# A change to a kernel

A Trainium2 kernel in Tile. Each change is traced through the code before it is run; then its result is given, and at the end why.

## The inputs

From the reference program:

~~~python
D_MODEL = 1024
BATCH = 1
SEQ = 1024
DEPTH = 1
GRID_W = 64
D_MIX = D_MODEL
D_CONV = D_MIX // 2
D_ATTN = D_MIX - D_CONV
HEAD_DIM = 64
N_HEADS = D_ATTN // HEAD_DIM
CONV_WIDTH = 31
NA_ROWS = 8
NA_COLS = 16
D_FF = -(-8 * D_MODEL // (3 * 256)) * 256
D_IN = 2 * D_CONV + 3 * D_ATTN
EPS = 1e-6
kernel_name = "hybrid_conformer_conv_neighbourhood_attn_block"
_drawn_inputs = setup_inputs
def setup_inputs(seed: int = 0) -> dict:
    key = jax.random.key(seed)
    ks = jax.random.split(key, 16)
    f32 = jnp.float32
    n = lambda k, shape, s: (jax.random.normal(k, shape, f32) * s).astype(f32)
    return {
        "x": n(ks[0], (BATCH, SEQ, D_MODEL), 1.0),
        "norm1_g": 1.0 + n(ks[1], (DEPTH, D_MODEL), 0.02),
        "w_in": n(ks[2], (DEPTH, D_MODEL, D_IN), D_MODEL ** -0.5),
        "q_norm_g": 1.0 + n(ks[3], (DEPTH, HEAD_DIM), 0.02),
        "k_norm_g": 1.0 + n(ks[4], (DEPTH, HEAD_DIM), 0.02),
        "rpb": n(ks[5], (DEPTH, N_HEADS, 2 * NA_ROWS - 1, 2 * NA_COLS - 1), 0.1),
        "dw_kernel": n(ks[6], (DEPTH, CONV_WIDTH, D_CONV), CONV_WIDTH ** -0.5),
        "dw_bias": n(ks[7], (DEPTH, D_CONV), 0.02),
        "conv_ln_g": 1.0 + n(ks[8], (DEPTH, D_CONV), 0.02),
        "conv_ln_b": n(ks[9], (DEPTH, D_CONV), 0.02),
        "w_out": n(ks[10], (DEPTH, D_MIX, D_MODEL), D_MIX ** -0.5),
        "norm2_g": 1.0 + n(ks[11], (DEPTH, D_MODEL), 0.02),
        "w_gate": n(ks[12], (DEPTH, D_MODEL, D_FF), D_MODEL ** -0.5),
        "w_up": n(ks[13], (DEPTH, D_MODEL, D_FF), D_MODEL ** -0.5),
        "w_down": n(ks[14], (DEPTH, D_FF, D_MODEL), D_FF ** -0.5),
    }
def setup_inputs(seed=0):
    import zlib
    import numpy as np
    out = dict(_drawn_inputs(seed))
    spreads = {}
    factors = {'norm1_g': 5.151,
     'q_norm_g': 8.0,
     'k_norm_g': 8.0,
     'rpb': 5.783,
     'dw_bias': 11.391,
     'conv_ln_g': 19.796,
     'conv_ln_b': 19.197,
     'norm2_g': 4.093}
    for name, (base, spread) in spreads.items():
        noise = np.random.default_rng([zlib.crc32(name.encode()), seed]).standard_normal(out[name].shape)
        drawn = base * np.exp(spread * noise) if base else spread * noise
        out[name] = __import__('jax').numpy.asarray(drawn.astype(out[name].dtype))
    for name, factor in factors.items():
        out[name] = (out[name] * factor).astype(out[name].dtype)
    return out
~~~

## The kernel

This version passes the check below. Parts that the changes do not touch are left out, as marked.

~~~python
import numpy as np
import concourse.bass as bass
import concourse.tile as tile
from concourse import bacc, bass_utils, mybir
F32 = mybir.dt.float32
F32R = mybir.dt.float32r
AF = mybir.ActivationFunctionType
OP = mybir.AluOpType
PSUM = bass.MemoryType.PSUM
P = 128
D = 1024
S = 1024
KB = D // P
DC = 512
NH = 8
HD = 64
CW = 31
FF = 2816
FB = FF // P
EPS = 1e-6
NEG = -1e30
GW = 64
AR = 12
SIDE = (16, 17, 18, 19, 20, 21, 22)
WIN = ((0, 24, 8), (8, 32, 0), (24, 32, 0), (40, 24, 0))
def layout(v):
# ... lines 27 to 29 left out
    qkv = w_in[:, 2 * DC:].reshape(4, 2, P, 3, 512).transpose(3, 0, 2, 1, 4)
    gu = np.stack([f["w_gate"], f["w_up"]]).reshape(2, KB, P, FB, P).transpose(3, 0, 2, 1, 4)
    wd = f["w_down"].reshape(FB, P, D)
    par = np.concatenate([
        f["norm1_g"].reshape(KB, P).T,
# ... lines 35 to 37 left out
        f["conv_ln_b"].reshape(4, P).T,
        np.concatenate([f["q_norm_g"]] * 2)[:, None],
        np.concatenate([f["k_norm_g"]] * 2)[:, None],
        f["norm2_g"].reshape(KB, P).T,
    ], axis=1)
    xt = f["x"].T.reshape(4, 2, P, 2, 512).transpose(3, 0, 2, 1, 4)
    out = {
# ... lines 45 to 49 left out
        "qkv": qkv.reshape(3, 4, P, 1024),
        "wo": f["w_out"],
        "gu": gu.reshape(FB, 2, P, KB * P),
        "wd": wd,
        "rpb": f["rpb"],
# ... lines 55 to 57 left out
def body(tc, a):
    from contextlib import ExitStack
    with ExitStack() as ctx:
        build(ctx, tc, a)
def build(ctx, tc, a):
    nc = tc.nc
    pe, act, dve, pool = nc.tensor, nc.scalar, nc.vector, nc.gpsimd
    sb = ctx.enter_context(tc.tile_pool(name="sb", bufs=1))
    ps = ctx.enter_context(tc.tile_pool(name="ps", bufs=1, space=PSUM))
    ctx.enter_context(tc.manual_schedule())
    dr = ctx.enter_context(tc.tile_pool(name="dr", bufs=1, space=bass.MemoryType.DRAM))
    def T(tag, shape, bufs, name, dt=F32):
        return sb.tile(shape, dt, tag=tag, bufs=bufs, name=name)
    def G(name, dt=F32):
        return T("G", [P, 1024], 21, name, dt)
    def R(name):
        return T("R", [P, 1024], 3, name)
    def H(name, dt=F32):
        return T("H", [P, 4096], 7, name, dt)
    def ST(name, dt=F32):
        return T("st", [P, 512], 5, name, dt)
    def SM(name, n=8):
        return T("sm", [P, 8], 16, name)[:, :n]
    def mm(name):
        return ps.tile([P, 512], F32, tag="mm", bufs=4, name=name)
    def tp(name):
        return ps.tile([P, 512], F32, tag="tp", bufs=2, name=name)
    def cv(name):
        return ps.tile([P, 1024], F32, tag="cv", bufs=1, name=name)
    def split(hi, lo, src, sub=(pool,)):
        act.copy(hi, src)
        n = src.shape[-1] // len(sub)
        for i, eng in enumerate(sub):
            sl = slice(i * n, (i + 1) * n)
            eng.tensor_tensor(*[w[..., sl] for w in (lo, src, hi.bitcast(F32))], OP.subtract)
    def mac(acc, l, r, start, stop):
        (lh, ll), (rh, rl) = l, r
        pe.matmul(acc, lh, rh, start=start, stop=False, skip_group_check=True)
        pe.matmul(acc, lh, rl, start=False, stop=False, skip_group_check=True)
        pe.matmul(acc, ll, rh, start=False, stop=stop, skip_group_check=True)
    def lr(w):
        return w[:, :512], w[:, 512:]
    woven = []
    def weave():
        if woven:
            woven.pop(0)()
    def unravel():
        while woven:
            weave()
    chunks, raws = [], {}
    pos = [0, 0]
    def want(src, name, dst, sub=(pool,)):
        chunks.append((src, name, dst, sub))
    def issue():
        if pos[0] < len(chunks):
            src, name, _, _ = chunks[pos[0]]
            if pos[0] not in raws:
                raws[pos[0]] = R(name + "r")
            d = raws[pos[0]]
            if len(src.shape) == 3:
                d = d.rearrange("p (k m) -> p k m", k=src.shape[1])
            sl = slice(512 if name == "wk0" else 0, None)
            nc.sync.dma_start(d[:, sl], src[:, sl])
            pos[0] += 1
    def take(n=1, ahead=True):
        for _ in range(n):
            i = pos[1]
            while pos[0] <= i:
                issue()
            _, _, dst, sub = chunks[i]
            hi, lo = dst()
            split(hi, lo, raws.pop(i), sub)
            pos[1] += 1
            if ahead and pos[0] < i + 4:
                issue()
    def take_parts(jobs, n=4, sub=pool):
        i = pos[1]
        hi, lo = chunks[i][2]()
        w = 1024 // n
        def part(o):
            sl = slice(o, o + w)
            split(hi[:, sl], lo[:, sl], raws[i][:, sl], (sub,))
            if o + w == 1024:
                raws.pop(i)
                issue()
        pos[1] += 1
        jobs.extend(lambda o=o: part(o) for o in range(0, 1024, w))
    def g_pair(name, into):
        def dst():
            hl = (G(name + "h", F32R), G(name + "l", F32R))
            into.append(hl)
            return hl
        return dst
    def quad(name, into):
        held, n = [], [0]
        def dst():
            if not held:
                held.append(H(name, F32R))
            o = n[0] * 2048
            n[0] += 1
            hl = (held[0][:, o:o + 1024], held[0][:, o + 1024:o + 2048])
            into.append(hl)
            return hl
        return dst
# ... lines 162 to 164 left out
    for k2 in range(4):
        want(a["qkv"][1, k2], f"wk{k2}", wkq if k2 < 2 else g_pair(f"wk{k2}", wn[1]), (dve, pool))
    for c in range(4):
        for i in (1, 0):
            want(a["ag"][4 * i + c], f"ag{i}{c}", g_pair(f"ag{i}{c}", wag[i, c]))
    for n in (0, 2):
        for k2 in range(4):
            want(a["qkv"][n, k2], f"w{n}{k2}", w0q if n == 0 and k2 < 2 else g_pair(f"w{n}{k2}", wn[n]))
    wo, woq = {}, []
    def wo_dst(d, k0):
        def dst():
            if (d, k0 // 4) == (1, 1):
                if not woq:
                    woq.append(H(f"wo{d}{k0}", F32R))
                o = k0 % 4 * 1024
                hl = (woq[0][:, o:o + 1024], woq[0][:, o + 1024:o + 2048])
            else:
                hl = (G(f"wo{d}{k0}h", F32R), G(f"wo{d}{k0}l", F32R))
            for j in range(2):
                wo[d, k0 + j] = [w[:, j * 512:(j + 1) * 512] for w in hl]
            return hl
        return dst
    for d in range(2):
        for k0 in (4, 6, 0, 2):
            want(a["wo"][k0 * P:(k0 + 2) * P, d * 512:(d + 1) * 512].rearrange("(k p) m -> p k m", p=P),
                 f"wo{d}{k0}", wo_dst(d, k0), (pool,) * 4 if d == 0 and k0 < 4 else (pool,))
    hT = [[H(f"hT{h}{w}", F32R).rearrange("p (k s) -> p k s", s=512) for w in range(2)] for h in range(2)]
    x_t, xr = {}, {}
    FIRST, SECOND, ALL = slice(0, 256), slice(256, 512), slice(0, 512)
    def load_x(t):
        x_t[t] = G(f"x{t}")
        nc.sync.dma_start(x_t[t], a["x"][t * P:(t + 1) * P, :])
    def load_xt(h, kp, sl):
        if (h, kp) not in xr:
            xr[h, kp] = G(f"xt{h}{kp}").rearrange("p (k s) -> p k s", s=512)
        ks = slice(1, 2) if (h, kp, sl) == (0, 0, FIRST) else slice(0, 2)
        nc.sync.dma_start(xr[h, kp][:, ks, sl], a["xt"][h, kp][:, ks, sl])
    xr[0, 0] = G("xt00").rearrange("p (k s) -> p k s", s=512)
    raws[0] = R("wk0r")
    ones = ST("ones")[:, :P]
    ident = T("ident", [P, P], 1, "ident")
    par = T("par", [P, 154], 1, "par")
    one = T("one", [P, 1], 1, "one")
    xa = ST("xa")[:, :258]
    nc.sync.dma_start(xa, a["xa"])
    nc.scalar.dma_start(raws[0][:, :512], chunks[0][0][:, :512])
# ... lines 211 to 219 left out
    qg, kg, g2 = par[:, 144:145], par[:, 145:146], par[:, 146:154]
    eps = T("eps", [P, 1], 1, "eps")
    dve.memset(eps, EPS)
    dve.memset(one, 1.0)
    warm = SM("warm", 1)
    act.activation(warm, eps, AF.Sqrt)
    pool.memset(ones, 1.0)
    run_up = tp("up")
    for _ in range(9):
        pe.matmul(run_up[:, :P], ones, ones, start=True, stop=True)
    pool.affine_select(ident, ones, pattern=[[-1, P]], compare_op=OP.is_equal, fill=0.0,
                       base=0, channel_multiplier=1)
    qgs = T("qgs", [P, 1], 1, "qgs")
    t1 = [dr.tile([NH, 16, 15, ncol], F32, name=f"t1{ty}") for ty, ncol in enumerate((24, 32, 24))]
    tf = {(rh, ty): dr.tile([16, 8, NH, AR * t1[ty].shape[-1]], F32, name=f"tf{rh}{ty}")
          for rh in range(2) for ty in range(3)}
    def rstd_of(ss, scale, name):
        n = ss.shape[-1]
        sd = SM(name + "d", n)
        act.activation(sd, ss, AF.Sqrt, bias=eps, scale=scale)
        r = SM(name + "r", n)
        dve.reciprocal(r, sd)
        return r
    r1 = T("r1", [P, 8], 1, "r1")
    def h_split(h, k, sl):
        src, g = xr[h, k // 2][:, k % 2, sl], g1[:, k:k + 1]
        if (h, sl) == (0, FIRST) and k < 2:
            g = xa[:, 256 + k:257 + k]
            if k == 0:
                src = xa[:, :256]
        hi, lo = [w[:, k, sl] for w in hT[h]]
        act.activation(hi, src, AF.Copy, scale=g)
        dve.scalar_tensor_tensor(lo, src, g, hi.bitcast(F32), OP.mult, OP.subtract)
    def bn_sum(t, ss=None):
        st, mv = T("bn", [P, 2, 6], 2, f"sb{t}"), SM(f"sv{t}", 2)
        ss = SM(f"s1{t}", 1) if ss is None else ss
        for i in range(2):
            dve.bn_stats(st[:, i], x_t[t][:, i * 512:(i + 1) * 512])
        dve.bn_aggr(mv, st)
        dve.scalar_tensor_tensor(ss, mv[:, 0:1], mv[:, 0:1], mv[:, 1:2], OP.mult, OP.add)
        return ss, 1.0
    def sq_sum(t, ss=None):
        ss = SM(f"s1{t}", 1) if ss is None else ss
        act.activation(cv(f"j{t}"), x_t[t], AF.Square, accum_out=ss)
        return ss, 1.0 / D
    def stats1(t):
        root1(t, *(bn_sum if t % 2 else sq_sum)(t))
    def root1(t, ss, scale):
        n = ss.shape[-1]
        sd = SM(f"sd1{t}", n)
        act.activation(sd, ss, AF.Sqrt, bias=eps, scale=scale)
        dve.reciprocal(r1[:, t:t + n], sd)
    rb = []
    def r_rows(h):
        if not rb:
            rb.append(G("rb"))
        pt = tp(f"rb{h}")
        for i in range(4):
            pe.transpose(pt[:, i * P:(i + 1) * P], r1[:, 4 * h + i:4 * h + i + 1].to_broadcast([P, P]), ident)
        dve.tensor_copy(rb[0][:, h * 512:(h + 1) * 512], pt)
    def nat(n, t, bank=mm):
        z = bank(f"z{n}{t}")
        h, o = divmod(t * P, 512)
        for k in range(KB):
            mac(z, [q[:, k, o:o + P] for q in hT[h]],
                [q[:, (k % 2) * 512:(k % 2) * 512 + 512] for q in wn[n][k // 2]], k == 0, k == KB - 1)
            weave()
        return z
    u = []
    def span(t):
        lo, hi = max(0, 15 - t), min(S, S + 15 - t)
        return slice(lo, hi), slice(lo + t - 15, hi + t - 15)
# ... lines 292 to 329 left out
    def side():
        next(sides, None)
    conv = conv_taps()
    def pump(n):
        for _ in range(n):
            if not next(conv, False):
                return
# ... lines 337 to 350 left out
    def head_scale(n, t, z, sd):
        r = SM(f"r{n}{t}")
        dve.reciprocal(r, sd)
        zn = ST(f"zn{n}{t}")
        dve.scalar_tensor_tensor(zn.rearrange("p (h d) -> p h d", d=HD), z.rearrange("p (h d) -> p h d", d=HD),
                                 r1[:, t:t + 1], r[:, :, None].to_broadcast([P, NH, HD]), OP.mult, OP.mult)
        return zn
# ... lines 358 to 368 left out
    vd = dr.tile([S, 512], F32, name="vd")
    def value_out(t, z):
        vs = ST(f"vs{t}")
        act.activation(vs, z, AF.Copy, scale=r1[:, t:t + 1])
        nc.scalar.dma_start(vd[t * P:(t + 1) * P, :], vs)
    pend = []
    def step(post=None, n_taps=4):
        todo = pend[:]
        pend.clear()
# ... lines 378 to 385 left out
    def head_post(n, t, z, lag=7):
        def f(n_taps):
            sd = head_sq(n, t, z)
            pump(2 + {(1, 5): 3, (0, 1): 2}.get((n, t), 0))
            zn = head_scale(n, t, z, sd)
            pump(1)
            woven.extend([lambda: None] * lag)
            woven.append(lambda: head_T(n, t, zn))
        return f
    def glu_step(c, h, part, accs, extra=None):
        acc = accs[part] = mm(f"gl{c}{h}{part}")
        w = [q.rearrange("p (k m) -> p k m", m=P) for q in wag[1 - part, c][0]]
# ... lines 398 to 402 left out
        def gate(n_taps):
            sg = accs["sg"] = ST(f"sg{c}{h}")
            row = rb[0][:, h * 512:(h + 1) * 512]
            dve.tensor_tensor(sg, acc, row, OP.mult)
            act.activation(sg, sg, AF.Sigmoid)
            pump(2 if (c, h) == (1, 0) else 1)
            dve.tensor_tensor(sg, sg, row, OP.mult)
            pump(n_taps - 2)
        def val(n_taps):
            if h == 0:
                u.append([G(f"u{c}"), False])
            dve.tensor_tensor(u[c][0][:, h * 512:(h + 1) * 512], acc, accs["sg"], OP.mult)
            u[c][1] = h == 1
            pump(3)
# ... lines 417 to 421 left out
        def fill1(ty):
            n = 15 * t1[ty].shape[-1]
            nc.sync.dma_start(t1[ty].rearrange("h j u b -> (h j) (u b)"), neg[:, :n])
        def fill2(rh, ty):
            n = 3 * AR * t1[ty].shape[-1] if ty != 1 else 2 * AR * 32
            for o in range(0, NH * AR * t1[ty].shape[-1], n):
                w = min(n, NH * AR * t1[ty].shape[-1] - o)
                nc.sync.dma_start(tf[rh, ty].rearrange("j i h c -> (j i) (h c)")[:, o:o + w], neg[:, :w])
        def run(ty, j):
            b0, shift = ((max(j - 8, 0), 15), (j, 7), (min(j, 8), 7))[ty]
            o = b0 - j + shift
            nc.sync.dma_start(t1[ty][:, j, :, b0:b0 + 16], a["rpb"][:, :, o:o + 16])
        def rows_of(rh, ty, i):
            ncol = t1[ty].shape[-1]
            a0 = max(i - 4, 0) if rh == 0 else min(i, 4)
            u0 = a0 - i + (7 if rh == 0 else 3)
            nc.sync.dma_start(tf[rh, ty][:, i, :, a0 * ncol:(a0 + 8) * ncol],
                              t1[ty][:, :, u0:u0 + 8, :].rearrange("h j u b -> j h (u b)"))
# ... lines 440 to 448 left out
    def behind(n=6):
        for _ in range(n):
            if aside_dma:
                aside_dma.pop(0)()
    def project(n, t, post):
        z = nat(n, t)
        step(post(n, t, z))
    zs = [mm(f"z1{t}") for t in range(4)]
    def four(kp, js, ts):
        for j, t in ((j, t) for j in js for t in ts):
            k = 2 * kp + j
            mac(zs[t], [q[:, k, t * P:(t + 1) * P] for q in hT[0]],
                [q[:, j * 512:(j + 1) * 512] for q in wn[1][kp]], k == 0, k == KB - 1)
# ... lines 462 to 508 left out
        woven[at_] = lambda k=k: h_split(1, k, ALL)
# ... lines 510 to 565 left out
    at = []
# ... lines 567 to 589 left out
    def score_exp(i, hh):
        e = es[i][:, hh]
        act.activation(e, e, AF.Exp, bias=mx.pop((i, hh)), scale=-1.0, accum_out=sums[i][:, hh:hh + 1])
    def both(i, s):
        for hh in range(2):
            score_max(i, hh, s)
            score_exp(i, hh)
    def score_norm(i):
        rs = sums.pop(i)
        dve.reciprocal(rs, rs)
        for hh in range(2):
            pool.tensor_scalar(es[i][:, hh], es[i][:, hh], rs[:, hh:hh + 1], 1.0, op0=OP.mult, op1=OP.mult)
    def flip(i):
        s_, hp = divmod(i, 4)
        m = 4 * WIN[order[s_][1]][1]
        if i % 2 == 0:
            cvs[i] = cv(f"p{i}")
        pp[i] = lr(cvs[i]) if i % 2 == 0 else [mm(f"p{i}{hh}") for hh in range(2)]
        for hh, pt in enumerate(pp[i]):
            for g in range(3):
                pe.transpose(pt[:m, g * P:(g + 1) * P], es[i][:, hh, g * m:(g + 1) * m], ident)
    def flip_out(i, hh=None):
        m = 4 * WIN[order[i // 4][1]][1]
        w = et[i][:m, :, :384]
        pTs[i] = [w[:, h].rearrange("p (n q) -> p n q", q=P) for h in range(2)]
        if hh is None:
            dve.tensor_copy(w, cvs[i].rearrange("p (h n) -> p h n", h=2)[:m, :, :384])
        else:
            act.copy(w[:, hh], pp[i][hh][:m, :384])
# ... lines 619 to 628 left out
    def at_of(s_):
        rh, cb = order[s_]
        o = rh * 512 + cb * P
        return [w[:, :, o:o + P] for w in at]
    def evac_hi(s_):
        if not at:
            at.extend(H(f"at{w}", F32R).rearrange("p (k s) -> p k s", s=S) for w in range(2))
        act.copy(at_of(s_)[0], os_[s_])
    def evac_lo(s_):
        hi, lo = at_of(s_)
        dve.tensor_tensor(lo, os_[s_], hi.bitcast(F32), OP.subtract)
    def value(t):
        z = nat(2, t, mm if t < 6 else tp)
        step(lambda n_taps: (value_out(t, z), pump(n_taps)))
    jobs = []
    def load_window(cb):
        load_vw(cb, 0, 1)
        load_vw(cb, 2, 3)
# ... lines 647 to 668 left out
    def second():
        both(2, score_mm(2))
        score_norm(2)
# ... lines 672 to 678 left out
    xd = dr.tile([KB, P, S], F32, name="xd")
    cm, xT, acc = [], {}, {}
    OUTER, INNER = "outer", "inner"
    def cols(w, sel):
        if sel == OUTER:
            return w.rearrange("p (b q) -> p b q", b=4)[:, 0:4:3]
        return w[:, P:3 * P] if sel == INNER else w
    def proj(m, h, ks, sel=None, every=1):
        out = cols(acc[m, h], sel)
        for n, k in enumerate(ks):
            r = [cols((w[:, k] if k < 4 else w[:, k - 4])[:, h * 512:(h + 1) * 512], sel) for w in (cm if k < 4 else at)]
            mac(out, [w[:, m % 4 * P:m % 4 * P + P] for w in wo[m // 4, k]], r, k == 4 and sel != INNER, k == 3)
            if n % every == every - 1:
                weave()
    def conv_T(t):
        y = cv(f"y{t}")[:, :512] if t in (0, 3) else tp(f"y{t}")
        for c in range(4):
            pe.transpose(y[:, c * P:(c + 1) * P], u[c][0][:, t * P:(t + 1) * P], ident)
        return y
# ... lines 698 to 721 left out
    def conv_silu(h, c):
        y = tp(f"z{h}{c}")
        for i in range(4):
            pe.transpose(y[:, i * P:(i + 1) * P], xh[4 * h + i][:, c * P:(c + 1) * P], ident)
        act.activation(y, y, AF.Silu, bias=lnb[:, c:c + 1], scale=lng[:, c:c + 1])
        hi, lo = [w[:, c, h * 512:(h + 1) * 512].rearrange("p (b j i) -> p b j i", b=4, j=16) for w in cm]
        split(hi, lo, y.rearrange("p (i b j) -> p b j i", b=4, j=16), (dve,))
    xh = []
    def load_xT(m):
        xT[m] = G(f"xT{m}")
        nc.sync.dma_start(xT[m], a["xp"][m])
    def resid(m, h):
        w = xT[m][:, h * 512:(h + 1) * 512]
        dve.tensor_tensor(w, acc[m, h], w, OP.add)
        nc.sync.dma_start(xd[m][:, h * 512:(h + 1) * 512], w)
    def fill(m, *ks):
        if not acc:
            act.activation(warm, eps, AF.Sqrt)
        if (m, 0) not in acc:
            acc[m, 0] = mm(f"pj{m}0")
        proj(m, 0, ks, OUTER)
# ... lines 743 to 795 left out
    conv_stats(0, conv_T(0))
    woven.extend([lambda: (weigh(31), evac_hi(7), evac_lo(7)), lambda: conv_stats(1, conv_T(1)), lambda: None])
    for t in range(2, 8):
        woven.extend([lambda t=t: conv_stats(t, conv_T(t)), lambda: None])
    ATTN, CONV = (4, 5, 6, 7), (0, 1, 2, 3)
    take()
    for m in range(2):
        proj(m, 0, ATTN, INNER, 2)
    take()
    for m in range(2, 4):
        acc[m, 0] = mm(f"pj{m}0")
        proj(m, 0, ATTN)
    cc = cv("pj01")
    acc[0, 1], acc[1, 1] = cc[:, :512], cc[:, 512:]
    proj(0, 1, ATTN)
    act.activation(warm, eps, AF.Silu)
    conv_silu(0, 0)
    proj(1, 1, ATTN)
    for m in range(6):
        load_xT(m)
    later = [(0, c) for c in range(1, 4)] + [(1, c) for c in range(4)]
    woven.extend(lambda q=q: conv_silu(*q) for q in later)
    for h, ms_ in ((0, range(4)), (1, (0, 1))):
        for k in CONV:
            for m in ms_:
                proj(m, h, (k,), None, 1 + (m + 1) % 2)
        for m in ms_:
            resid(m, h)
        if h == 0:
            take(2)
    for m in range(6, 8):
        load_xT(m)
    take(2)
    ssum, rn, rows = {}, {}, {}
    def square(m, h, eng=pool):
        sq = ST(f"sq2{m}{h}")
        act.activation(sq, xT[m][:, h * 512:(h + 1) * 512], AF.Square)
        if h not in ssum:
            ssum[h] = sq
        else:
            eng.tensor_tensor(ssum[h], ssum[h], sq, OP.add)
    def token_sums(h):
        pt = tp(f"ss{h}")
        for t in range(4):
            pe.matmul(pt[:, t:t + 1], ssum[h][:, t * P:(t + 1) * P], one, start=True, stop=True)
        sd, rn[h] = SM(f"r2{h}d", 4), SM(f"r2{h}r", 4)
        act.activation(sd, pt[:, :4], AF.Sqrt, bias=eps, scale=1.0 / D)
        dve.reciprocal(rn[h], sd)
    def token_rows(h):
        rows[h] = tp(f"rw{h}")
        for t in range(4):
            pe.transpose(rows[h][:, t * P:(t + 1) * P], rn[h][:, t:t + 1].to_broadcast([P, P]), ident)
    def norm2(k, h):
        w = xT[k][:, h * 512:(h + 1) * 512]
        dve.scalar_tensor_tensor(w, w, g2[:, k:k + 1], rows[h], OP.mult, OP.mult)
    HK, QF = KB // 2, FB // 2
    raw_gu, top, tsum = {}, {}, {}
    def load_gu(i, j):
        if i < FB:
            raw_gu[i, j] = R(f"gu{i}{j}")
            nc.sync.dma_start(raw_gu[i, j], a["gu"][ms[i], j])
    def t_sums(i, ns):
        (b11, b21), (b12, b22) = lr(raw_gu[i, 0]), lr(raw_gu[i, 1])
        for n in ns:
            if n in (1, 3):
                tsum[i, n // 2] = G(f"ts{i}{n}")
            o = lr(tsum[i, (n - 1) // 2])[(n - 1) % 2]
            l, r = ((b12, b11), (b22, lr(tsum[i, 0])[0]), (b22, b12), (b21, lr(tsum[i, 0])[1]))[n - 1]
            dve.tensor_tensor(o, l, r, OP.subtract)
    ORDER = ("m1", "m6", "m7", "m2", "m5", "m4", "m3")
    ms = [m + h * QF for m in range(QF) for h in range(2)]
    products = [(i, p) for p in ("m1", "m2", "m7", "m4", "m6", "m5", "m3") for i in range(2)]
    PARTS = {"m1": {-7: ("P1", "P6"), -5: ("P2", "P5", "P7"), -3: ("P3", "P4")},
             "m2": {-1: ("P1", "P6"), 0: ("P2", "P5", "P7"), 2: ("P3", "P4")}}
    FIRST_I = {"m1": 4, "m2": 6}
    parted = lambda i, p: i >= FIRST_I.get(p, FB)
    products += [(i, p) for i in range(2, FB) for p in ORDER if not parted(i, p)]
    starts = {i: products.index((i, "m6")) for i in range(2, FB, 2)}
    parts_at = {}
    for i, n0 in starts.items():
        for m, at_ in PARTS.items():
            for o, g in at_.items() if parted(i, m) else ():
                parts_at.setdefault(n0 + o, []).append((m, i, g))
    LEAD = {"load": 2, "P1": -2, "P6": -2, "P7": -2, "P4": -1}
    tasks = [(n, ip) for n, ip in enumerate(products)]
    for n, gs in parts_at.items():
        for m, i, g in gs:
            tasks += [(n - LEAD[q] - 0.5, (m, i, q)) for q in (("load",) if "P1" in g else ()) + g if q in LEAD]
    tasks.sort(key=lambda w: w[0])
    quad, raw4, sum4 = {}, {}, {}
    def prep_part(m, i, p):
        j, o = (m, i), 512 * (m == "m2")
        if p == "load":
            raw4[j] = G(f"qr{i}{m}")
            for b in range(2):
                nc.sync.dma_start(raw4[j][:, b * 512:(b + 1) * 512], a["gu"][ms[i + b], 0][:, o:o + 512])
            return
        w = raw4[j]
        w11, w12, w21, w22 = [w[:, o:o + 256] for o in range(0, 1024, 256)]
        if p == "P1":
            quad[j, 0] = lr(G(f"qa{i}{m}", F32R))
            split(*quad[j, 0], w[:, :512], (pool,))
        elif p == "P6":
            sum4[j] = G(f"qs{i}{m}")
            s1, s2, s3, s4 = [sum4[j][:, o:o + 256] for o in range(0, 1024, 256)]
            for o, l, r, op in ((s1, w21, w22, OP.add), (s2, s1, w11, OP.subtract),
                                (s3, w11, w21, OP.subtract), (s4, w12, s2, OP.subtract)):
                dve.tensor_tensor(o, l, r, op)
            quad[j, 1] = lr(G(f"qb{i}{m}", F32R))
            split(*quad[j, 1], sum4[j][:, :512], (pool,))
        elif p == "P7":
            quad[j, 2] = lr(G(f"qc{i}{m}", F32R))
            split(*quad[j, 2], sum4[j][:, 512:], (pool,))
        else:
            t = ST(f"qd{i}{m}", F32R)
            quad[j, 3] = t[:, :256], t[:, 256:]
            split(*quad[j, 3], w22, (pool,))
    tok_raw, tok4, tmp4, pair_sl = {}, {}, {}, [None]
    def quarter_of(m, q):
        k, c = divmod(q, 2)
        k = 2 * k + HK * (m == "m2")
        return [w[:, k:k + 2, c * 256:c * 256 + 256] for w in h2]
    def tok_full(m, q):
        if (m, q // 2) not in tok_raw:
            tok_raw[m, q // 2] = G(f"qt{m}{q // 2}").rearrange("p (c k s) -> p c k s", c=2, s=256)
        hi, lo = quarter_of(m, q)
        pool.tensor_tensor(tok_raw[m, q // 2][:, q % 2], hi.bitcast(F32), lo.bitcast(F32), OP.add)
    def tok_sum(m, n):
        x11, x12, x21, x22 = [tok_raw[m, g][:, c] for g in range(2) for c in range(2)]
        o, l, r = {1: (x11, x12, x11), 3: (x12, x22, x12), 2: (x22, x22, x11), 4: (x21, x21, x22)}[n]
        dve.tensor_tensor(o, l, r, OP.subtract)
    def tok_split(m, n):
        g, c = {1: (0, 0), 2: (1, 1), 3: (0, 1), 4: (1, 0)}[n]
        if n == 4:
            tok4[m, n] = quarter_of(m, 1)
        else:
            t = G(f"qT{n}{m}", F32R).rearrange("p (w k s) -> p w k s", w=2, s=256)
            tok4[m, n] = [t[:, 0], t[:, 1]]
        split(*tok4[m, n], tok_raw[m, g][:, c], (pool,))
    TOK = {6: (tok_full, "m1", 0), 8: (tok_full, "m1", 3), 9: (tok_full, "m1", 2), 10: (tok_full, "m1", 1),
           11: (tok_sum, "m1", 1), 12: (tok_sum, "m1", 3), 15: (tok_sum, "m1", 2), 16: (tok_split, "m1", 2),
           17: (tok_sum, "m1", 4), 19: (tok_split, "m1", 1), 20: (tok_split, "m1", 3), 21: (tok_split, "m1", 4),
           22: (tok_full, "m2", 0), 23: (tok_full, "m2", 3), 25: (tok_full, "m2", 1), 27: (tok_full, "m2", 2),
           28: (tok_sum, "m2", 1), 30: (tok_sum, "m2", 3), 31: (tok_split, "m2", 3), 32: (tok_sum, "m2", 2),
           33: (tok_split, "m2", 1), 34: (tok_split, "m2", 2), 36: (tok_sum, "m2", 4), 37: (tok_split, "m2", 4)}
    def part(m, i, p):
        j = (m, i)
        if p == "P1":
            tmp4[j] = ST(f"qu{i}{m}"), {}
        t, banks = tmp4[j]
        w = {"P1": 0, "P2": 0, "P6": 1, "P5": 1, "P3": 1}.get(p, 2)
        if p in ("P1", "P6", "P7"):
            banks[w] = (tp if w == 2 else mm)(f"q{i}{w}{m}")
        acc = banks[w][:, :256]
        q, h = {"P1": (0, 0), "P2": (0, 1), "P5": (1, 0), "P6": (1, 1), "P7": (2, 0), "P3": (2, 1), "P4": (3, 0)}[p]
        l = [w[:, h * 256:h * 256 + 256] for w in quad[j, q]]
        n = {"P5": 1, "P6": 2, "P7": 3, "P4": 4}.get(p)
        r = tok4[m, n] if n else quarter_of(m, {"P1": 0, "P2": 2, "P3": 3}[p])
        for k in range(2):
            mac(acc, [w[:, k * P:(k + 1) * P] for w in l], [w[:, k] for w in r],
                k == 0 and p in ("P1", "P6", "P7"), k == 1)
        c1, u = t[:, :256], t[:, 256:]
        if p == "P2":
            if m == "m1":
                gt[i], gt[i + 1] = G(f"g{i}"), G(f"g{i + 1}")
            else:
                sl[i], sl[i + 1] = lr(cv(f"sl{i}"))
        to = gt if m == "m1" else sl
        o = {"P2": lambda: to[i][:, :256], "P3": lambda: to[i][:, 256:512], "P4": lambda: to[i + 1][:, :256],
             "P5": lambda: to[i + 1][:, 256:512], "P7": lambda: to[i + 1][:, 256:512], "P1": lambda: c1,
             "P6": lambda: u}[p]()
        r = gt[i + 1][:, 768:] if m == "m2" else o
        if p in ("P1", "P2"):
            act.copy(o, acc)
        else:
            dve.tensor_tensor(r if p == "P5" else o, acc, {"P4": u, "P7": r}.get(p, c1), OP.add)
        if m == "m2" and p in ("P3", "P4"):
            b = i + (p == "P4")
            dve.tensor_tensor(sl[b], sl[b], gt[b][:, :512], OP.add)
            act.activation(sl[b], sl[b], AF.Silu)
    def prep(n=1, upto=None):
        while tasks and (n > 0 if upto is None else tasks[0][0] <= upto):
            n -= 1
            job = tasks.pop(0)[1]
            if len(job) == 3:
                prep_part(*job)
                continue
            i, p = job
            if i > 1 and p == ("m6" if parted(i, "m1") else "m1"):
                t_sums(i, (1, 2))
            elif i > 1 and p == ("m7" if parted(i, "m1") else "m6"):
                t_sums(i, (3, 4))
            b = {"m1": (0, 0), "m2": (0, 1), "m3": (1, 1)}.get(p)
            m = {"m5": 0, "m6": 1, "m7": 2, "m4": 3}.get(p)
            src = lr(raw_gu[i, b[0]])[b[1]] if b else lr(tsum[i, m // 2])[m % 2]
            top[i, p] = lr(G(f"t{i}{p}", F32R))
            split(*top[i, p], src, (dve,) if i < 2 and p in ("m1", "m2", "m6", "m5") else (pool,))
            if (i, p) == (0, "m2"):
                load_gu(1, 1)
            if (i, p) == (1, "m7"):
                load_gu(2, 0)
            if (i, p) == (0, "m3"):
                load_gu(2, 1)
            if (i, p) == (1, "m3"):
                load_gu(3, 0)
            if i > 1 and p == ("m7" if parted(i, "m2") else "m2"):
                load_gu(i + 1, 1)
            if i > 1 and p == "m3":
                load_gu(i + 2, 0)
    sop = {}
    h2 = [H(f"h2{w}", F32R).rearrange("p (k s) -> p k s", s=512) for w in range(2)]
    def block(r, k):
        return xT[k % HK + HK * (r[1] == "2")][:, 512 * (r[0] == "2"):512 * (r[0] == "2") + 512]
    def left(n, k, sub=pool):
        if n not in sop:
            q = H(n, F32R).rearrange("p (w k s) -> p w k s", w=2, s=512)
            sop[n] = [[q[:, h, i] for i in range(HK)] for h in range(2)]
        o, l, r, op = {"S3": ("21", "11", "21", OP.subtract), "A22": ("22", "22", "22", None),
                       "S2": ("22", "22", "21", OP.subtract), "S1": ("11", "22", "11", OP.add),
                       "S4": ("12", "12", "22", OP.subtract)}[n]
        if op is not None:
            dve.tensor_tensor(block(o, k), block(l, k), block(r, k), op)
        split(sop[n][0][k], sop[n][1][k], block(o, k), (sub,))
    def h2_one(k):
        norm2(k, 0)
        split(h2[0][:, k], h2[1][:, k], xT[k][:, :512])
    for i, j in ((0, 0), (0, 1), (1, 0)):
        load_gu(i, j)
    units = [(m, 0) for m in range(4, 8)] + [(m, 1) for m in range(2, 8)]
    for m in range(4):
        square(m, 0)
    beside = {(2, 5): [lambda: token_sums(0)], (3, 1): [lambda: token_rows(0)],
              (4, 5): [lambda: t_sums(0, (1, 2))], (5, 5): [lambda: t_sums(0, (3, 4))],
              (7, 3): [lambda: t_sums(1, (1, 2))], (7, 5): [lambda: t_sums(1, (3, 4))]}
    for kb, at_ in enumerate(((3, 3), (3, 7), (4, 3), (4, 7), (5, 3), (5, 7), (6, 3), (6, 7))):
        beside.setdefault(at_, []).append(lambda kb=kb: h2_one(kb))
    for m, h in units:
        for n in range(KB):
            woven.append(lambda fs=beside.get((m, n), ()) if h else (): [f() for f in fs])
        acc[m, h] = mm(f"pj{m}{h}")
        proj(m, h, ATTN + CONV)
        unravel()
        resid(m, h)
        square(m, h, pool if (m, h) != (7, 1) else dve)
        if (m, h) == (4, 0):
            for t in range(2):
                square(t, 1)
        if h == 1 and m in (3, 4, 5, 6):
            prep()
    sop["A11"], sop["A12"] = ([[w[:, o + k] for k in range(HK)] for w in h2] for o in (0, HK))
    sd = dr.tile([QF, P, 7 * 512], F32, name="sd")
    LEFT = {"m1": "A11", "m2": "A12", "m3": "S4", "m4": "A22", "m5": "S1", "m6": "S2", "m7": "S3"}
    gt, bank, sl, u2, late = {}, {}, {}, {}, []
    def product(i, p):
        w = {"m1": "A", "m2": "A", "m7": "D", "m4": "D"}.get(p, "B")
        alone = p == "m2" and parted(i, "m1")
        first = p in ("m1", "m6", "m7") or alone
        if alone:
            if i % 2 == 0:
                pair_sl[0] = lr(cv(f"A{i}"))
            bank[i, w] = pair_sl[0][i % 2]
        elif first:
            bank[i, w] = (tp if w == "D" and i > 1 else mm)(f"{w}{i}")
        acc, (th, tl), s = bank[i, w], top.pop((i, p)), sop[LEFT[p]]
        for k in range(HK):
            mac(acc, [q[:, k * P:(k + 1) * P] for q in (th, tl)], [s[h][k] for h in range(2)],
                k == 0 and first, k == HK - 1)
            weave()
        return acc
    def gate2(i, acc):
        dve.tensor_tensor(acc, acc, u2[i], OP.add)
        act.activation(acc, acc, AF.Silu)
    def up2(i, r, acc):
        dve.tensor_tensor(r, acc, r, OP.mult)
        keep(i, 1, r)
    def evac(i, p, acc):
        if p == "m1":
            gt[i] = G(f"g{i}")
        l, r = lr(gt[i])
        if p == "m1":
            (act.copy if i else dve.tensor_copy)(l, acc)
        elif p == "m6":
            u2[i] = ST(f"u2{i}")
            dve.tensor_tensor(u2[i], acc, l, OP.add)
            if i < 2:
                gate2(i, bank[i, "D"])
        elif p == "m2":
            sl[i] = ST(f"sl{i}") if i < 2 else acc
            if parted(i, "m1"):
                dve.tensor_tensor(acc, acc, l, OP.add)
            act.activation(sl[i], acc, AF.Silu)
        elif p in ("m5", "m7"):
            dve.tensor_tensor(r, acc, l if p == "m7" else r, OP.add)
            if i < 2 and p == "m5":
                up2(i, r, bank[i, "D"])
        elif p == "m3":
            dve.tensor_tensor(l, acc, l, OP.add)
            dve.tensor_tensor(l, sl[i], l, OP.mult)
            keep(i, 0, l)
        elif i > 1:
            gate2(i, acc)
            late.append(lambda: up2(i, r, acc))
    kept = {}
    def keep(i, j, w):
# ... lines 1100 to 1105 left out
        if all((2 * k + hh, jj) in seen for hh in range(2) for jj in range(2)):
            g11, g21, g12, g22 = kept[0, 0], kept[0, 1], kept[1, 0], kept[1, 1]
            q = [G(f"sd{k}{n}") for n in range(2)]
            (s1, s2), (s3, s4) = lr(q[0]), lr(q[1])
            def f(n):
                o, x, y, op = ((s1, g21, g22, OP.add), (s2, s1, g11, OP.subtract),
                               (s3, g11, g21, OP.subtract), (s4, g12, s2, OP.subtract))[n]
                dve.tensor_tensor(o, x, y, op)
                if n in (1, 3):
                    nc.sync.dma_start(sd[k][:, n // 2 * 1024:n // 2 * 1024 + 1024], q[n // 2])
            extra.extend(lambda n=n: f(n) for n in range(4))
    seen, extra = set(), []
    SEQ = ("m1", "m2", "m6", "m5", "m7", "m3", "m4")
    COL = {"m1": 4, "m2": 5, "m6": 1, "m5": 0, "m7": 2, "m3": 3, "m4": 6}
    items = [(p, k) for p in SEQ for k in range(QF)]
    wd, sraw, blk, t2, ops, om = {}, {}, {}, {}, {}, {}
    def load_wd(k, h):
        if k not in wd:
            if k < 18:
                wd[k] = G(f"wd{k}")
            else:
                if k == 18:
                    om["wd"] = H("wdh")
                wd[k] = om["wd"][:, (k - 18) * 1024:(k - 17) * 1024]
        nc.sync.dma_start(wd[k][:, h * 512:(h + 1) * 512], a["wd"][k, :, h * 512:(h + 1) * 512])
    def load_item(n):
# ... lines 1132 to 1134 left out
        if n % 2 == 0:
            sraw[n // 2] = R(f"sr{n}")
        w = lr(sraw[n // 2])[n % 2]
        nc.sync.dma_start(w, sd[k][:, COL[p] * 512:(COL[p] + 1) * 512])
        if p == "m1":
            load_wd(k, 0)
        if p == "m2":
            load_wd(k + QF, 0)
            load_wd(k, 1)
        if p == "m6":
            load_wd(k + QF, 1)
    def t2_at(k):
        if 0 not in t2:
            t2[0] = H("t2")
        return (t2[0] if k < 8 else om["m1"])[:, k % 8 * 512:k % 8 * 512 + 512]
    def prep_item(n):
        if n >= len(items):
            return
        p, k = items[n]
        load_item(n + 4)
        if n % 2 == 0:
            blk[n // 2] = H(f"op{n}", F32R).rearrange("p (n w s) -> p n w s", n=2, s=512)
        q = blk[n // 2][:, n % 2]
        w1, w2 = wd[k], wd.get(k + QF)
        if p == "m2":
            dve.tensor_tensor(w1[:, :512], w1[:, 512:], w1[:, :512], OP.subtract)
        if p == "m6":
            dve.tensor_tensor(t2_at(k), w2[:, 512:], w1[:, :512], OP.subtract)
        if p == "m7":
            dve.tensor_tensor(w1[:, 512:], w2[:, 512:], w1[:, 512:], OP.subtract)
        if p == "m4":
            dve.tensor_tensor(w2[:, :512], w2[:, :512], t2_at(k), OP.subtract)
        src = {"m1": lambda: w1[:, :512], "m2": lambda: w2[:, :512], "m3": lambda: w2[:, 512:],
               "m4": lambda: w2[:, :512], "m5": lambda: w1[:, :512], "m7": lambda: w1[:, 512:],
               "m6": lambda: t2_at(k)}[p]()
        split(q[:, 0], q[:, 1], lr(sraw[n // 2])[n % 2], (dve,))
        split(q[:, 2], q[:, 3], src, (dve,))
        ops[n] = q
    n_prep = [0]
    def prep_items(n):
        for _ in range(n):
            prep_item(n_prep[0])
            n_prep[0] += 1
    after = {0: lambda: (token_sums(1), act.activation(warm, eps, AF.Silu)),
             1: lambda: [(norm2(k, 1), left("S3", k)) for k in range(HK)],
             2: lambda: [(norm2(k + HK, 1), left("A22", k)) for k in range(HK)],
             3: lambda: [left("S2", k, dve) for k in range(HK)],
             5: lambda: [left("S1", k) for k in range(HK)],
             7: lambda: [left("S4", k) for k in range(HK)]}
    for n, (i, p) in enumerate(products):
        if n == 1:
            woven.extend([lambda: None, lambda: token_rows(1)])
        pacc = product(i, p)
        evac(i, p, pacc)
        if n in after:
            after[n]()
        if late and p != "m4":
            late.pop(0)()
        due = extra and p in ("m2", "m5", "m7", "m6", "m3")[:5 if parted(i, "m2") else 4]
        if due and not parted(i, "m1"):
            extra.pop(0)()
        for m, i0, g in parts_at.get(n, ()):
            for q in g:
                part(m, i0, q)
        if n < 6:
            prep((1, 1, 1, 1, 1, 1)[n])
        else:
            prep(upto=n + 4)
        if due and parted(i, "m1"):
            extra.pop(0)()
        if n in TOK:
            TOK[n][0](*TOK[n][1:])
        if i == FB - 1 and p == "m7":
            for q in range(4):
                load_item(q)
        if i == FB - 1 and p in ("m5", "m4", "m3"):
            prep_items(1 + (p == "m5"))
    while late:
        late.pop(0)()
    while extra:
        extra.pop(0)()
    GA = [mm(f"A{t}d") for t in range(4)]
    GB = [tp("B0d"), tp("B1d"), *lr(cv("B2d"))]
    res = {}
    def load_res(p, t):
        tok, d = {"m2": (0, 0), "m3": (0, 1), "m4": (1, 0), "m7": (1, 1)}[p]
        res[p, t] = ST(f"res{p}{t}")
        nc.sync.dma_start(res[p, t], xd[4 * d + t][:, tok * 512:(tok + 1) * 512])
    def store(p, t, w, queue=None, o=0):
        tok, d = {"m2": (0, 0), "m3": (0, 1), "m4": (1, 0), "m7": (1, 1)}[p]
        o += tok * 512
        (queue or (nc.scalar if p == "m4" else nc.sync)).dma_start(a["out"][4 * d + t][:, o:o + w.shape[-1]], w)
    def quarter(w, o, t):
        return w[:, o + t * 512:o + t * 512 + 512]
    def finish(p, t):
        acc = (GA if p in ("m1", "m2", "m7", "m4") else GB)[t]
        if p == "m1":
            if t == 0:
                om["m1"] = H("om1")
            (dve.tensor_copy, act.copy)[t % 2](quarter(om["m1"], 2048, t), acc)
        elif p == "m2":
            dve.tensor_tensor(res[p, t], acc, res[p, t], OP.add)
            store(p, t, res[p, t])
        elif p == "m6":
            if t == 0:
                om["u"] = H("ou")
            dve.tensor_tensor(quarter(om["u"], 0, t), acc, quarter(om["m1"], 2048, t), OP.add)
        elif p == "m5":
            dve.tensor_tensor(quarter(om["u"], 2048, t), acc, quarter(om["m1"], 2048, t), OP.add)
        else:
            w = {"m7": quarter(om["u"], 2048, t), "m3": quarter(om["m1"], 2048, t), "m4": quarter(om["u"], 0, t)}[p]
            dve.tensor_tensor(w, acc, w, OP.add)
            if (p, t) != (SEQ[-1], 3):
                store(p, t, w)
    def add_res(p, t):
        w = {"m7": quarter(om["u"], 2048, t), "m3": quarter(om["m1"], 2048, t), "m4": quarter(om["u"], 0, t)}[p]
        pool.tensor_tensor(w, w, res[p, t], OP.add)
    def down(n, t):
        p, k = items[n]
        acc, q = (GA if p in ("m1", "m2", "m7", "m4") else GB)[t], ops[n]
        mac(acc, [q[:, 2 + h, t * P:(t + 1) * P] for h in range(2)], [q[:, h] for h in range(2)],
            k == 0 and p in ("m1", "m6", "m7"), k == QF - 1)
    for s, p in enumerate(SEQ):
        for k in range(QF - 2):
            n = s * QF + k
# ... lines 1260 to 1262 left out
            if p == "m2" and k < 4:
                load_res(p, k)
            for q, at_, k0 in (("m7", "m7", 0), ("m4", "m7", 4), ("m3", "m3", 0)):
                if p == at_ and 0 <= k - k0 < 4:
                    load_res(q, k - k0)
                if p == at_ and 0 <= k - k0 - 2 < 4:
                    add_res(q, k - k0 - 2)
# ... lines 1270 to 1282 left out
        acc, part_ = GB[half][:, :256], slice(half * 256, half * 256 + 256)
# ... lines 1284 to 1289 left out
def kernel(**inputs):
# ... lines 1291 to 1293 left out
    for k, v in arrays.items():
        ins[f"in_{k}"] = v
        aps[k] = nc.dram_tensor(f"in_{k}", v.shape, mybir.dt.from_np(v.dtype), kind="ExternalInput").ap()
    aps["out"] = nc.dram_tensor("out_0_dram", (KB, P, S), F32, kind="ExternalOutput").ap()
# ... lines 1298 to 1303 left out
~~~

## The check

Each version is built for the chip and then run in the instruction-level simulator with its race detector on. The run must end, and the outputs must be finite and agree with the reference within bounds. A version can fail by a data race, a semaphore race, a deadlock, NaN or inf, wrong values, a read of memory that it has not written, or a refusal by the build. The simulator fills memory that was never written with NaN and refuses most reads of bytes that still belong to an earlier tile. Tile gives a tile its slot at its first write; tiles of one tag take their slots in the order in which the code first writes them, while other ready work may be reordered; a deadlock over slots is found when the kernel is built.

## Change 1, to the kernel above

~~~diff
--- before.py
+++ after.py
@@ -71,13 +71,13 @@
     def G(name, dt=F32):
         return T("G", [P, 1024], 21, name, dt)
     def R(name):
-        return T("R", [P, 1024], 3, name)
+        return T("R", [P, 1024], 4, name)
     def H(name, dt=F32):
         return T("H", [P, 4096], 7, name, dt)
     def ST(name, dt=F32):
         return T("st", [P, 512], 5, name, dt)
     def SM(name, n=8):
-        return T("sm", [P, 8], 16, name)[:, :n]
+        return T("sm", [P, 8], 12, name)[:, :n]
     def mm(name):
         return ps.tile([P, 512], F32, tag="mm", bufs=4, name=name)
     def tp(name):
@@ -187,7 +187,7 @@
     for d in range(2):
         for k0 in (4, 6, 0, 2):
             want(a["wo"][k0 * P:(k0 + 2) * P, d * 512:(d + 1) * 512].rearrange("(k p) m -> p k m", p=P),
-                 f"wo{d}{k0}", wo_dst(d, k0), (pool,) * 4 if d == 0 and k0 < 4 else (pool,))
+                 f"wo{d}{k0}", wo_dst(d, k0), (pool,) * 4 if d == 0 and k0 < 4 else (dve,) if d == 1 else (pool,))
     hT = [[H(f"hT{h}{w}", F32R).rearrange("p (k s) -> p k s", s=512) for w in range(2)] for h in range(2)]
     x_t, xr = {}, {}
     FIRST, SECOND, ALL = slice(0, 256), slice(256, 512), slice(0, 512)
@@ -822,10 +822,9 @@
         for m in ms_:
             resid(m, h)
         if h == 0:
-            take(2)
+            take(4)
     for m in range(6, 8):
         load_xT(m)
-    take(2)
     ssum, rn, rows = {}, {}, {}
     def square(m, h, eng=pool):
         sq = ST(f"sq2{m}{h}")
@@ -864,12 +863,13 @@
             dve.tensor_tensor(o, l, r, OP.subtract)
     ORDER = ("m1", "m6", "m7", "m2", "m5", "m4", "m3")
     ms = [m + h * QF for m in range(QF) for h in range(2)]
-    products = [(i, p) for p in ("m1", "m2", "m7", "m4", "m6", "m5", "m3") for i in range(2)]
+    products = [(i, p) for i0 in (0, 2) for p in ("m1", "m2") for i in (i0, i0 + 1)]
+    products += [(i, p) for p in ("m7", "m4", "m6", "m5", "m3") for i in range(2)]
     PARTS = {"m1": {-7: ("P1", "P6"), -5: ("P2", "P5", "P7"), -3: ("P3", "P4")},
              "m2": {-1: ("P1", "P6"), 0: ("P2", "P5", "P7"), 2: ("P3", "P4")}}
     FIRST_I = {"m1": 4, "m2": 6}
     parted = lambda i, p: i >= FIRST_I.get(p, FB)
-    products += [(i, p) for i in range(2, FB) for p in ORDER if not parted(i, p)]
+    products += [(i, p) for i in range(2, FB) for p in ORDER if not parted(i, p) and (i > 3 or p not in ("m1", "m2"))]
     starts = {i: products.index((i, "m6")) for i in range(2, FB, 2)}
     parts_at = {}
     for i, n0 in starts.items():
@@ -877,7 +877,7 @@
             for o, g in at_.items() if parted(i, m) else ():
                 parts_at.setdefault(n0 + o, []).append((m, i, g))
     LEAD = {"load": 2, "P1": -2, "P6": -2, "P7": -2, "P4": -1}
-    tasks = [(n, ip) for n, ip in enumerate(products)]
+    tasks = [(n - 3 * ((n < 18) and ip[1] == "m3"), ip) for n, ip in enumerate(products)]
     for n, gs in parts_at.items():
         for m, i, g in gs:
             tasks += [(n - LEAD[q] - 0.5, (m, i, q)) for q in (("load",) if "P1" in g else ()) + g if q in LEAD]
@@ -932,8 +932,8 @@
             t = G(f"qT{n}{m}", F32R).rearrange("p (w k s) -> p w k s", w=2, s=256)
             tok4[m, n] = [t[:, 0], t[:, 1]]
         split(*tok4[m, n], tok_raw[m, g][:, c], (pool,))
-    TOK = {6: (tok_full, "m1", 0), 8: (tok_full, "m1", 3), 9: (tok_full, "m1", 2), 10: (tok_full, "m1", 1),
-           11: (tok_sum, "m1", 1), 12: (tok_sum, "m1", 3), 15: (tok_sum, "m1", 2), 16: (tok_split, "m1", 2),
+    TOK = {9: (tok_full, "m1", 0), 10: (tok_full, "m1", 3), 11: (tok_full, "m1", 2), 12: (tok_full, "m1", 1),
+           13: (tok_sum, "m1", 1), 14: (tok_sum, "m1", 3), 15: (tok_sum, "m1", 2), 16: (tok_split, "m1", 2),
            17: (tok_sum, "m1", 4), 19: (tok_split, "m1", 1), 20: (tok_split, "m1", 3), 21: (tok_split, "m1", 4),
            22: (tok_full, "m2", 0), 23: (tok_full, "m2", 3), 25: (tok_full, "m2", 1), 27: (tok_full, "m2", 2),
            28: (tok_sum, "m2", 1), 30: (tok_sum, "m2", 3), 31: (tok_split, "m2", 3), 32: (tok_sum, "m2", 2),
@@ -981,27 +981,17 @@
                 prep_part(*job)
                 continue
             i, p = job
-            if i > 1 and p == ("m6" if parted(i, "m1") else "m1"):
-                t_sums(i, (1, 2))
-            elif i > 1 and p == ("m7" if parted(i, "m1") else "m6"):
-                t_sums(i, (3, 4))
+            if i > 1 and p in ("m6", "m7"):
+                t_sums(i, (1, 2) if p == "m6" else (3, 4))
             b = {"m1": (0, 0), "m2": (0, 1), "m3": (1, 1)}.get(p)
             m = {"m5": 0, "m6": 1, "m7": 2, "m4": 3}.get(p)
             src = lr(raw_gu[i, b[0]])[b[1]] if b else lr(tsum[i, m // 2])[m % 2]
             top[i, p] = lr(G(f"t{i}{p}", F32R))
             split(*top[i, p], src, (dve,) if i < 2 and p in ("m1", "m2", "m6", "m5") else (pool,))
-            if (i, p) == (0, "m2"):
-                load_gu(1, 1)
-            if (i, p) == (1, "m7"):
-                load_gu(2, 0)
-            if (i, p) == (0, "m3"):
-                load_gu(2, 1)
-            if (i, p) == (1, "m3"):
-                load_gu(3, 0)
-            if i > 1 and p == ("m7" if parted(i, "m2") else "m2"):
-                load_gu(i + 1, 1)
-            if i > 1 and p == "m3":
+            if p == ("m7" if i in (2, 3) or parted(i, "m2") else "m2"):
                 load_gu(i + 2, 0)
+            if p == "m3":
+                load_gu(i + 2, 1)
     sop = {}
     h2 = [H(f"h2{w}", F32R).rearrange("p (k s) -> p k s", s=512) for w in range(2)]
     def block(r, k):
@@ -1019,14 +1009,14 @@
     def h2_one(k):
         norm2(k, 0)
         split(h2[0][:, k], h2[1][:, k], xT[k][:, :512])
-    for i, j in ((0, 0), (0, 1), (1, 0)):
+    for i, j in ((0, 0), (0, 1), (1, 0), (1, 1)):
         load_gu(i, j)
     units = [(m, 0) for m in range(4, 8)] + [(m, 1) for m in range(2, 8)]
     for m in range(4):
         square(m, 0)
     beside = {(2, 5): [lambda: token_sums(0)], (3, 1): [lambda: token_rows(0)],
               (4, 5): [lambda: t_sums(0, (1, 2))], (5, 5): [lambda: t_sums(0, (3, 4))],
-              (7, 3): [lambda: t_sums(1, (1, 2))], (7, 5): [lambda: t_sums(1, (3, 4))]}
+              (6, 4): [lambda: t_sums(1, (1, 2))], (6, 5): [lambda: t_sums(1, (3, 4))]}
     for kb, at_ in enumerate(((3, 3), (3, 7), (4, 3), (4, 7), (5, 3), (5, 7), (6, 3), (6, 7))):
         beside.setdefault(at_, []).append(lambda kb=kb: h2_one(kb))
     for m, h in units:
@@ -1045,7 +1035,7 @@
     sop["A11"], sop["A12"] = ([[w[:, o + k] for k in range(HK)] for w in h2] for o in (0, HK))
     sd = dr.tile([QF, P, 7 * 512], F32, name="sd")
     LEFT = {"m1": "A11", "m2": "A12", "m3": "S4", "m4": "A22", "m5": "S1", "m6": "S2", "m7": "S3"}
-    gt, bank, sl, u2, late = {}, {}, {}, {}, []
+    gt, bank, sl, u2, late, pair_b = {}, {}, {}, {}, [], []
     def product(i, p):
         w = {"m1": "A", "m2": "A", "m7": "D", "m4": "D"}.get(p, "B")
         alone = p == "m2" and parted(i, "m1")
@@ -1055,7 +1045,12 @@
                 pair_sl[0] = lr(cv(f"A{i}"))
             bank[i, w] = pair_sl[0][i % 2]
         elif first:
-            bank[i, w] = (tp if w == "D" and i > 1 else mm)(f"{w}{i}")
+            if w == "B" and i < 2:
+                if i == 0:
+                    pair_b.extend(lr(cv("B01")))
+                bank[i, w] = pair_b[i]
+            else:
+                bank[i, w] = (tp if w == "D" and i > 1 else mm)(f"{w}{i}")
         acc, (th, tl), s = bank[i, w], top.pop((i, p)), sop[LEFT[p]]
         for k in range(HK):
             mac(acc, [q[:, k * P:(k + 1) * P] for q in (th, tl)], [s[h][k] for h in range(2)],
@@ -1080,7 +1075,7 @@
             if i < 2:
                 gate2(i, bank[i, "D"])
         elif p == "m2":
-            sl[i] = ST(f"sl{i}") if i < 2 else acc
+            sl[i] = ST(f"sl{i}") if i < 4 else acc
             if parted(i, "m1"):
                 dve.tensor_tensor(acc, acc, l, OP.add)
             act.activation(sl[i], acc, AF.Silu)
@@ -1175,15 +1170,15 @@
         for _ in range(n):
             prep_item(n_prep[0])
             n_prep[0] += 1
-    after = {0: lambda: (token_sums(1), act.activation(warm, eps, AF.Silu)),
-             1: lambda: [(norm2(k, 1), left("S3", k)) for k in range(HK)],
-             2: lambda: [(norm2(k + HK, 1), left("A22", k)) for k in range(HK)],
-             3: lambda: [left("S2", k, dve) for k in range(HK)],
-             5: lambda: [left("S1", k) for k in range(HK)],
-             7: lambda: [left("S4", k) for k in range(HK)]}
+    after = {1: lambda: act.activation(warm, eps, AF.Silu),
+             2: lambda: [(norm2(k, 1), left("S3", k)) for k in range(HK)],
+             3: lambda: [(norm2(k + HK, 1), left("A22", k, dve)) for k in range(HK)],
+             4: lambda: [left("S2", k, dve) for k in range(HK)],
+             9: lambda: [left("S1", k) for k in range(HK)],
+             11: lambda: [left("S4", k) for k in range(HK)]}
     for n, (i, p) in enumerate(products):
-        if n == 1:
-            woven.extend([lambda: None, lambda: token_rows(1)])
+        if n in (1, 2):
+            woven.extend([lambda: None, lambda n=n: (token_sums, token_rows)[n - 1](1)])
         pacc = product(i, p)
         evac(i, p, pacc)
         if n in after:
@@ -1196,8 +1191,8 @@
         for m, i0, g in parts_at.get(n, ()):
             for q in g:
                 part(m, i0, q)
-        if n < 6:
-            prep((1, 1, 1, 1, 1, 1)[n])
+        if n < 8:
+            prep()
         else:
             prep(upto=n + 4)
         if due and parted(i, "m1"):
~~~

### Trace

1. Hunks in order.
- `R` goes from 3 to 4 bufs (4096 B each); `sm` from 16 to 12 bufs (32 B each).
- The `d == 1` output weights subtract on `dve` instead of `pool`.
- `take(2)` + `take(2)` becomes one `take(4)`.
- `products` moves m1 and m2 of i=2,3 ahead of m7 of i=0. The m3 task keys for n<18 drop by 3, and the `TOK` entries at 6..12 shift.
- `prep` gets new `t_sums` and `load_gu` conditions. A fourth `load_gu` is issued up front, and `t_sums(1)` moves into unit 6.
- m6, m5 and m3 of i<2 use a `cv` pair. `sl[2]` and `sl[3]` become `ST`.
- `after`, `token_sums(1)`, `token_rows(1)` and the first eight `prep` calls are rescheduled.

2. Space in SBUF, per partition: G 21×4096=86016, R 4×4096=16384, H 7×16384=114688, st 5×2048=10240, sm 12×32=384, which is 227712. Adding ident 512, par 640 padded, one/eps/qgs/r1 128 and bn 128 gives 229120. The Trainium skill gives 224 KiB active, 229376 B, so at most 256 B remain. It also names a 16 KiB descriptor scratch, but the earlier version already sums to 225152, above 208 KiB, so that reserve is evidently not taken here. Tags in left-out lines could still use these bytes. The total cannot be closed completely, and the printed part fits.

3. Can 12 `sm` slots deadlock? `warm` is held throughout. The printed users are `token_sums` (2 per half), `rstd_of`, `root1`, `bn_sum` and `head_scale`, each consumed within a few lines. `score_max`, `head_sq` and `conv_stats` are left out, so their peak stays unverified; the printed ones come nowhere near 12.

4. `take(4)`: which tiles are earlier? The d=1 chunks k0=4,6 go to `woq` (H); k0=0,2 take four G. Live G at that point: `wo` d=0 8, xT[0..5] 6, new 4 = 18; then xT[6], xT[7] give 20 of 21. Are the conv tiles gone? Eight `proj` calls with odd m each weave in the h=0 loop, and seven `conv_silu` jobs are queued, so they are consumed. The DVE subtract has SBUF operands and the raw chunks were split in order, so it is legal.

5. Product list: 0 (0,m1), 1 (1,m1), 2 (0,m2), 3 (1,m2), 4 (2,m1), 5 (3,m1), 6 (2,m2), 7 (3,m2), 8/9 m7, 10/11 m4, 12/13 m6, 14/15 m5, 16/17 m3, then 18..22 for i=2 (m6, m7, m5, m4, m3), 23..27 for i=3, and i=4 from 28. No product is lost or doubled, and `starts[4]` stays 28.

6. Task order is 0..13, then (0,m3), (0,m5), (1,m3), (1,m5), because the sort is stable on keys 13 and 14. Units (3..6, 1) run tasks 0..3; n=0..7 run 4..11; n=8 runs (0,m6); n=9 (1,m6), (0,m3); n=10 (0,m5), (1,m3); n=11 (1,m5); n=14 (2,m6). Every `top[i, p]` is made before its `top.pop`.

7. R slots. (0,0), (0,1), (1,0), (1,1) fill four. Task (0,m2) after unit (5,1) calls `load_gu(2, 0)`. Is (0,0) finished? `t_sums(0, (3, 4))` ran at (5,5), m1 after unit (3,1), and m2 just before the load, so yes. Task (1,m2) after unit (6,1) calls `load_gu(3, 0)`; the new places (6,4) and (6,5) put `t_sums(1)` before it, so (1,0) is finished. (0,m3) at n=9 then frees (0,1) for (2,1), and (1,m3) at n=10 frees (1,1) for (3,1). `t_sums(2, (1, 2))` runs at n=14, after (2,1) was requested. At i=2, m7 frees (2,0) for (4,0) and m3 frees (2,1) for (4,1). At i=4, m2 comes after both `t_sums` calls. From i=6, m7 does. Never more than four are live.

8. G slots through the early products. After unit (7,1): xT 8, tsum 4, t 4 = 16. n=0..3 end at 17, 18, 18, 18. n=4 is 19 and n=5 is 20, since xT is now held longer. n=6: (2,m2) frees one to 19, (0,m4) takes it to 20, and `tsum[0, 1]` ends. n=9: S1 ends xT[0..3], and after two tasks plus the first `tok_raw` the count is 16. n=11: S4 ends xT[4..7]. The longer hold of xT stays under 21.

9. G slots later, at n=20. `keep` of i=1 fills `extra` at 17; f(0), f(1), f(2) run at 18, 19, 20, and f(3) at 23. Live at the write of `qT3m1`: gt1..gt3 3, sd0 pair 2, raw4 1, t2m4 and t2m3 2, tok_raw 2, qT 3, qa/qs/qb 3, tsum30, tsum31, t3m6, t3m7 4 = 20. Even counting gt0, whose last printed read is f(2), gives 21. Then `tok_raw["m1", 0]` ends. n=21 starts from 18 and reaches 19; f(3) at 23 precedes P2's gt4 and gt5. It fits, though closely.

10. `st` slots: sl0 at n=2, sl1 at 3, sl2 at 6, sl3 at 7, `u2[0]` at 12 makes five. `gate2(0)` in the same `evac` ends `u2[0]`, so `u2[1]` at 13 can follow. `ssum[1]` is last read at n=1. At 21: sl2, sl3, u2[2], qu4 = 4; at 23: sl3, qu4, qd4, u2[3] = 4. No slot cycle.

11. PSUM. A0..A3 fill the four `mm` at n=5 at most, and A0 and A1 end at 2 and 3. A2 and A3 end at 6 and 7 because Silu now writes `ST`; D0 and D1 take slots at 8 and 9. `pair_b` uses two halves of [P,1024], one 2 KiB bank each, so per the Trainium skill the start of B1 clears only its own bank's bits and leaves B0's sum alone. m6, m5, m3 accumulate in order there. The next `cv` is A4 at n=30, after 17. At 21..25, `mm` holds at most B2 or B3 plus two part banks. `tp` holds D2 until the late `up2` at 22, then P7 at 23 and D3 at 24: two.

12. Values. A of i=2 is read as m1 at 4, then m2 adds at 6 and `sl[2]` takes Silu. l = gt[2] is read by m6 and m7 and rewritten by m3, all later. The second operand of m3's multiply is SBUF, and `sl` is SBUF too.

13. S blocks. `after` runs S3 at 2, A22 at 3, S2 at 4, S1 at 9, S4 at 11: the same mutation order. Uses are at 8, 10, 12, 14, 16. `token_sums(1)` is woven in product 1 and `token_rows(1)` in product 2 (four weaves each, two jobs), before `norm2(k, 1)` in `after[2]`. `lambda n=n` binds n correctly. H: h2 2 + S3, A22, S2, S1, S4 = 7.

14. `TOK`: quarters 0, 3, 2, 1 are read at 9..12; sums 1 and 3 at 13 and 14 read x12 and x22 already made. The split at 21 overwrites h2 quarter 1 of m1; nonparted m1 products ended at 5 and `tok_full` of that quarter at 12.

15. Weighing: no fault appears. The riskiest new access is the earlier reuse of R slot (1,0) by `load_gu(3, 0)`, closed by `(6, 5): [lambda: t_sums(1, (3, 4))]`. Remaining doubt lies in the margin of at most 256 B and the unseen `sm` users. The forecast is a pass.

Verdict before the run: it passes the check (chance of passing: 82 in 100).

### Result

The version passed the check. It also gave the right result on a Trainium2 chip.

## Why change 1 passed

A near version deadlocked:

~~~text
DeadlockException: Deadlock detected!
Tile q41m1_4509 (needed by I-4510, InstMatmult from kernel.py::95) is waiting for a slot of tag 'mm' of pool 'ps' (bufs=4); all of that tag's slots are held by A2_4093, A3_4124, B2_4404, q40m1_4501.
If the tiles on a line above must be live at the same time, raise bufs= for their tag or give some of them another tag.
  line 1293, in kernel: with tile.TileContext(nc) as tc:
~~~

From that version to this one:

~~~diff
--- before.py
+++ after.py
@@ -1076,5 +1076,5 @@
                 gate2(i, bank[i, "D"])
         elif p == "m2":
-            sl[i] = ST(f"sl{i}") if i < 2 else acc
+            sl[i] = ST(f"sl{i}") if i < 4 else acc
             if parted(i, "m1"):
                 dve.tensor_tensor(acc, acc, l, OP.add)
~~~

The place that the near version shows to be tight is the PSUM tag `mm` with four slots, now that m1 and m2 of i=2,3 run as products 4 to 7, well before their m3 at 22 and 27. The line that keeps it right is `sl[i] = ST(f"sl{i}") if i < 4 else acc`: the Silu result goes to SBUF, so A2 and A3 are last read at products 6 and 7.

With `i < 2`, `sl[2]` and `sl[3]` are the banks themselves, held until `dve.tensor_tensor(l, sl[i], l, OP.mult)` in m3. B2 opens at product 18 and is also held to m3 at 22. The parts `"P1"` and `"P6"` of i=4 come at 28 − 7 = 21, one product earlier. P1 takes the fourth slot, `q40m1`, and P6 needs a fifth, `q41m1`. That is the message's list: A2, A3, B2, q40m1.

No slot can come free: P6's matmul precedes in the code those of product 22 (A2 and B2), of product 27 (A3) and of `"P2"` at 23, which is read from q40m1, and under `tc.manual_schedule()` the tensor engine issues its matmuls in the order written. The four-slot limit comes from the code and the message. In the passing version only B2 and the two part banks are live there, three of four.

The trace in hindsight. The forecast was right. Step 11 decided it: "A2 and A3 end at 6 and 7 because Silu now writes `ST`", with at most "B2 or B3 plus two part banks" at 21 to 25. Step 10 shows that the added `ST` tiles fit five slots.

Step 3's list of the printed `sm` users leaves out `sq_sum`, which also takes an `SM` tile; nothing rests on it.

Step 15 ranked the early reuse of an R slot as the riskiest access; the near version shows the `mm` slots to be a tight place that one line protects. Steps 2 and 3 rested partly on left-out lines, and step 2 also inferred that the descriptor scratch is not deducted. The pass settles that the space fits and that 12 `sm` slots cause no deadlock; the chip run adds a right result.

To carry over. Under `tc.manual_schedule()`, when a product is moved ahead of others on the tensor engine, list the PSUM tiles of its tag live at each later first write, and, where they hold all of that tag's slots, check that at least one held bank's last reader does not wait for a matmul coded after that write.
